# A change to a kernel

A Trainium2 kernel in Tile. Each change is traced through the code before it is run; then its result is given, and at the end why.

## The inputs

From the reference program:

~~~python
D_MODEL = 1024
BATCH = 1
SEQ = 256
DEPTH = 1
GRID_W = 64
CTX_LEN = 256
HG_DIM = 128
HG_WIDTH = D_MODEL // 2
HG_HEADS = HG_WIDTH // HG_DIM
MLP_WIDTH = D_MODEL - HG_WIDTH
MLP_HEADS = 4
MLP_DIM = MLP_WIDTH // MLP_HEADS
MLP_CHUNK = 128
SCAN_CHUNK = 32
MIX_WIDTH = HG_WIDTH + MLP_WIDTH
PROJ_WIDTH = 5 * HG_WIDTH + 2 * MLP_WIDTH
D_FF = 2816
CONV_W = 3
EPS = 1e-6
PLE_DIM = 256
BRANCH_WIDTH = D_MODEL // 2
N_BRANCH = 3
FOX_HEAD_DIM = 64
FOX_HEADS = BRANCH_WIDTH // FOX_HEAD_DIM
FOX_WIDTH = FOX_HEADS * FOX_HEAD_DIM
FOX_BLOCK = 128
SC_WIDTH = BRANCH_WIDTH
SC_KERNEL = 3
DN_HEAD_DIM = 128
DN_HEADS = BRANCH_WIDTH // DN_HEAD_DIM
DN_WIDTH = DN_HEADS * DN_HEAD_DIM
DN_CONV = 4
DN_CHUNK = 64
D_FF_2 = 128 * ((8 * D_MODEL // 3 + 127) // 128)
FFN_CONV = 3
IN_SIZES = (3 * FOX_WIDTH, FOX_HEADS, 3 * SC_WIDTH, 3 * DN_WIDTH, DN_HEADS, DN_HEADS, DN_WIDTH, N_BRANCH * D_MODEL)
IN_WIDTH = sum(IN_SIZES)
_drawn_inputs = setup_inputs
def setup_inputs(seed=0):
    out = dict(first_inputs(seed))
    for name, value in second_inputs(seed + 1).items():
        if name != "x":
            out[name + "_2"] = value
    return out
def setup_inputs(seed=0):
    import zlib
    import numpy as np
    out = dict(_drawn_inputs(seed))
    spreads = {}
    factors = {'ctx': 8.0,
     'c_ctx': 8.0,
     'hg_norm': 2.909,
     'sgu_norm_g': 2.85,
     'sgu_norm_b': 8.0,
     'b_spatial': 2.812,
     'conv_b': 8.0,
     'g_mix_2': 2.927,
     'fox_q_gain_2': 132.15,
     'fox_k_gain_2': 200.0,
     'dn_norm_gain_2': 34.179,
     'g_ffn_2': 14.934,
     'g_ple_2': 200.0,
     'w_ple_gate_2': 24.336,
     'p_2': 8.0,
     'b_fox_f_2': 6.396,
     'w_ple_2': 8.0}
    for name, (base, spread) in spreads.items():
        noise = np.random.default_rng([zlib.crc32(name.encode()), seed]).standard_normal(out[name].shape)
        drawn = base * np.exp(spread * noise) if base else spread * noise
        out[name] = __import__('jax').numpy.asarray(drawn.astype(out[name].dtype))
    for name, factor in factors.items():
        out[name] = (out[name] * factor).astype(out[name].dtype)
    return out
~~~

## The kernel

This version passes the check below. Parts that the changes do not touch are left out, as marked.

~~~python
from itertools import chain
import numpy as np
import concourse.bass as bass
from concourse import mybir
F32 = mybir.dt.float32
F32R = mybir.dt.float32r
I32 = mybir.dt.int32
AF = mybir.ActivationFunctionType
ALU = mybir.AluOpType
AX = mybir.AxisListType
PSUM = bass.MemoryType.PSUM
EPS = 1e-6
NEG = -(2.0 ** 127)
HD = 128 ** -0.5
def view(a, dims):
    return bass.AP(a.tensor, a.offset, [list(a.ap[0])] + [list(d) for d in dims])
def bcol(a, n):
    return view(a, [[0, n]])
VEC = {}
_n = 0
for _name, _w in (
    ("c", 8), ("c_ctx", 8), ("norm_mix", 8), ("b_ada", 48), ("norm_ffn", 8), ("hg_norm", 4),
    ("conv_b", 22), ("conv_w", 198), ("norm_final", 8), ("g_mix", 8), ("g_ffn", 8), ("g_ple", 8),
    ("fox_q", 1), ("fox_k", 1), ("dn_gain", 1), ("sc_conv", 12), ("dn_conv", 48), ("ffn_conv", 132),
):
    VEC[_name] = _n
    _n += _w
# ... lines 28 to 51 stand in the diff
        for _ in g:
            pass
def interleave(main, fill, ratio=1.0):
    owed = 0.0
    alive = True
    for _ in main:
        owed += ratio
        while alive and owed >= 1.0:
            owed -= 1.0
            alive = next(fill, StopIteration) is not StopIteration
    for _ in fill:
        pass
class Net:
    def __init__(self, tc, A, out, dbg=None):
        self.tc, self.nc, self.A, self.out, self.dbg = tc, tc.nc, A, out, dbg or {}
    def dump(self, name, ap):
        if name in self.dbg:
            self.nc.sync.dma_start(self.dbg[name], ap)
    def plan_weights(self):
# ... lines 71 to 82 stand in the diff
        for j in range(4):
            add(("out1", j), A["w_out1"][j])
        for j in range(22):
            add(("up1", j), A["w_up1"][j])
        for j in range(11):
            add(("down1", j), A["w_down1"][j])
        for j in range(20):
            if j == 4:
                add(("in2s", 0), A["w_in2s"][0])
            add(("in2", j), A["w_in2"][j])
        for t in range(2):
            for half in range(2):
                for j in range(2):
                    add(("in2", 20 + 4 * t + 2 * half + j), A["w_in2"][20 + 4 * t + 2 * half + j])
                add(("br2", 2 * t + half), A["w_br2"][2 * t + half])
        for j in range(28, 32):
            add(("in2", j), A["w_in2"][j])
        for j in (4, 5):
            add(("br2", j), A["w_br2"][j])
        for j in range(4):
            add(("o2", j), A["w_o2"][j])
        for j in range(22):
            add(("up2", j), A["w_up2"][j])
        for j in range(11):
            add(("down2", j), A["w_down2"][j])
        add(("ple", 0), A["w_ple"][0])
        for j in range(4):
            add(("pg", j), A["w_pg"][j])
        self.plan = plan
        self.loaded, self.ready, self.used = 0, 0, 0
        self.raw, self.split = {}, {}
        self.by_pool = {("up1", j) for j in range(22)}
        self.also = {}
        self.place = {}
    def _load(self):
        key, ap, _ = self.plan[self.loaded]
        n = ap.shape[1]
        t = self.place.pop(key)() if key in self.place else self.wraw.tile([128, n], F32, tag="raw", name="raw")
        self.nc.sync.dma_start(t[:], ap)
        self.raw[key] = t
        self.loaded += 1
        for dst, src in self.also.pop(key, ()):
            self.nc.sync.dma_start(dst, src)
    def _split(self):
# ... lines 127 to 130 left out
        if sp:
            raw = self.raw.pop(key)
            parts = []
            if key[0] == "in2s":
                both = self.whi.tile([128, 8, 2, 16], F32R, tag="hi", name="both")
                src = raw[:].rearrange("p (k c) -> p k c", k=8)
                self.hilo(both[:, :, 0], both[:, :, 1], src)
                parts, n = both[:].rearrange("p k a c -> p k (a c)"), 0
# ... lines 139 to 142 left out
                hi = whi.tile([128, c.stop - at], F32R, tag="hi", name="hi")
# ... lines 144 to 150 left out
    def weights(self, key, look=1):
        assert self.plan[self.used][0] == key, (self.plan[self.used][0], key)
        self.used += 1
        while self.ready < min(self.used + look, len(self.plan)):
            self._split()
        while self.loaded < min(self.used + (10 if self.used < 8 else 4), len(self.plan)):
            self._load()
        return self.split.pop(key) if self.plan[self.used - 1][2] else self.raw.pop(key)
    def mm3(self, ps, wh, wl, xh, xl, start, stop):
        mm = self.nc.tensor.matmul
        mm(ps, wh, xh, start=start, stop=False)
        mm(ps, wl, xh, start=False, stop=False)
        mm(ps, wh, xl, start=False, stop=stop)
    @staticmethod
    def block(parts, i):
        c = slice(i % 8 * 128, i % 8 * 128 + 128)
        return [t[:, c] for t in parts[i // 8]]
# ... lines 168 to 172 left out
    def product(self, ps, parts, b0, K, xh, xl, tok=slice(0, 256)):
        for k in range(K):
            wh, wl = self.block(parts, b0 + k)
            self.mm3(ps, wh, wl, xh[:, k, tok], xl[:, k, tok], k == 0, k == K - 1)
    def panel(self, key, xh, xl, look=1):
        parts = self.weights(key, look)
        ps = self.pm.tile([128, 2, 256], F32, tag="mm", name="ps")
        for m in range(2):
            self.product(ps[:, m], parts, 8 * m, 8, xh, xl)
        return ps
    def pair(self, i, cols=256):
        return [self.hp.tile([128, 8, cols], F32R, tag=f"h{i}{p}", name=f"h{i}{p}") for p in "hl"]
# ... lines 185 to 187 left out
    def two_wide(self, keys, xh, xl, n, mid):
        parts = [self.weights(key, 2 - i) for i, key in enumerate(keys)]
        ps = [[self.pm.tile([128, n], F32, tag="mm", name="psw") for _ in range(2)] for _ in keys]
        for k in range(4):
            for p, t in zip(parts, ps):
                for m in range(2):
                    wh, wl = self.block(p, 8 * m + k)
                    self.mm3(t[m][:], wh, wl, xh[:, k], xl[:, k], k == 0, False)
        mid()
        for p, t in zip(parts, ps):
            for m in range(2):
                for k in range(4, 8):
                    wh, wl = self.block(p, 8 * m + k)
                    self.mm3(t[m][:], wh, wl, xh[:, k], xl[:, k], False, k == 7)
        return ps
    def two_panels(self, keys, xh, xl, mid=None):
        parts = [self.weights(key, 2 - i) for i, key in enumerate(keys)]
        ps = [self.pm.tile([128, 2, 256], F32, tag="mm", name="ps") for _ in keys]
        for k in range(4):
            for p, t in zip(parts, ps):
                for m in range(2):
                    wh, wl = self.block(p, 8 * m + k)
                    self.mm3(t[:, m], wh, wl, xh[:, k], xl[:, k], k == 0 and m == 0, False)
        if mid is not None:
            mid()
        for p, t in zip(parts, ps):
            for m in range(2):
                for k in range(4, 8):
                    wh, wl = self.block(p, 8 * m + k)
                    self.mm3(t[:, m], wh, wl, xh[:, k], xl[:, k], False, k == 7 and m == 1)
        return ps
    def panels(self, name, n, xh, xl):
        first = self.two_panels([(name, 0), (name, 1)], xh, xl)
        for j in range(n):
            yield j, first[j] if j < 2 else self.panel((name, j), xh, xl)
    def tokens(self, parts, xh, xl, b):
        ps = self.pm.tile([128, 256], F32, tag="mm", name="psv")
        t = slice(b * 128, b * 128 + 128)
        for k in range(8):
            wh, wl = self.rows_of(parts, k, 256)
            self.mm3(ps[:], xh[:, k, t], xl[:, k, t], wh, wl, k == 0, k == 7)
        return ps
    def rsqrt(self, r, x, n):
        nc = self.nc
        c = r.shape[1]
        v, t = (self.small.tile([128, c], F32, tag=t, name=t) for t in ("rv", "rt"))
# ... lines 234 to 242 left out
    def table(self, func, after):
        t = self.small.tile([128, 1], F32, tag="tbl", name="tbl")
        self.nc.scalar.activation(t[:], after, func, bias=self.eps[:], scale=0.0)
    def token_sums(self, acc):
        st = self.pc.tile([128, 2], F32, tag="ch", name="st")
        for b in range(2):
            self.nc.tensor.matmul(st[:, b : b + 1], acc[:, b * 128 : b * 128 + 128], self.ones[:, 0:1], start=True, stop=True)
        return st
    def rstd(self, acc, n):
# ... lines 252 to 264 stand in the diff
        nc = self.nc
        dg = self.small.tile([128, 256], F32, tag="diag", name="dg", bufs=1)
        for b in range(2):
            nc.vector.tensor_scalar(dg[:, b * 128 : b * 128 + 128], self.eye, cols[:, b : b + 1], None, ALU.mult)
        ps = self.pc.tile([128, 256], F32, tag="ch", name="bc")
        nc.tensor.matmul(ps[:], self.ones, dg[:], start=True, stop=True)
        return ps
    def square_add(self, acc, x, first, gain=1.0):
        nc = self.nc
        if first:
            nc.scalar.activation(acc, x, AF.Square, scale=gain)
        else:
            sq = self.small.tile([128, 256], F32, tag="sq", name="sq")
            nc.scalar.activation(sq[:], x, AF.Square, scale=gain)
            nc.vector.tensor_tensor(acc, acc, sq[:], ALU.add)
# ... lines 280 to 288 stand in the diff
                self.hilo(hh[:, k], hl[:, k], h[:])
            else:
                sh = shift[:, k : k + 1]
                nc.scalar.activation(hh[:, k], h[:], AF.Identity, bias=sh)
                nc.vector.scalar_tensor_tensor(hl[:, k], h[:], sh, hh[:, k].bitcast(F32), ALU.add, ALU.subtract)
    def build(self):
        tc, nc, A = self.tc, self.nc, self.A
        from contextlib import ExitStack
        with ExitStack() as es:
            pool = lambda name, bufs, **kw: es.enter_context(tc.tile_pool(name=name, bufs=bufs, **kw))
            self.cpool = pool("cst", 1)
            self.wraw, self.whi, self.wlo = pool("wraw", 3), pool("whi", 4), pool("wlo", 4)
            self.small = pool("small", 2)
            self.res = pool("res", 2)
            self.hp = pool("h", 1)
            self.extra = None
            self.pm, self.pc = pool("pm", 4, space=PSUM), pool("pc", 4, space=PSUM)
            self.plan_weights()
            vec = self.cpool.tile([128, NV], F32, name="vec")
            nc.scalar.dma_start(vec[:], A["vec"])
            self.V = lambda name, n, at=0: vec[:, VEC[name] + at : VEC[name] + at + n]
# ... lines 310 to 317 stand in the diff
            self.lev = lambda n: cst[:, CST["lev"] + 128 * n : CST["lev"] + 128 * n + 128]
            self.ind = cst[:, CST["ind"] : CST["ind"] + 64]
            self.fold = cst[:, CST["fold"] : CST["fold"] + 16]
            self.eps = self.cpool.tile([128, 1], F32, name="eps")
            nc.vector.memset(self.eps[:], EPS)
            self.rows = self.cpool.tile([128, NR], F32, name="rows")
            self.also["in1", 6] = [(self.rows[:], A["rows"])]
            self.mod = self.cpool.tile([128, 48], F32, name="mod")
# ... lines 326 to 328 left out
            with tc.tile_pool(name="ple", bufs=1) as P, tc.tile_pool(name="plew", bufs=2) as W2:
                p = P.tile([128, 2, 256], F32, name="p")
                nc.scalar.dma_start(p[:].rearrange("p k t -> p (k t)"), A["pT"])
# ... lines 332 to 336 left out
    def mixer1(self, x):
        tc, nc, A, V = self.tc, self.nc, self.A, self.V
        ctxp = tc.tile_pool(name="mix1", bufs=1)
        P = ctxp.__enter__()
        work = tc.tile_pool(name="mix1w", bufs=2)
        W2 = work.__enter__()
        ctx = P.tile([128, 8, 256], F32, tag="ctx", name="ctx")
        self.also["in1", 0] = [(ctx[:].rearrange("p k t -> p (k t)"), A["ctxT"])]
        sgu = P.tile([128, 1024], F32, name="sgu")
# ... lines 346 to 362 stand in the diff
                w = self.weights(("ada", 8 * g + k))
                for j in range(4):
                    nc.tensor.matmul(ps[32 * j : 32 * j + 32], cs[:, k], w[:, 512 * j : 512 * j + 512],
                                     start=k == 0, stop=k == 7, tile_position=(0, 32 * j))
                if k < 7:
# ... lines 368 to 407 stand in the diff
                nc.scalar.activation(K[:, d, c], ps[:, 0:256], AF.Sigmoid, scale=-1.0)
                fc = W2.tile([128, 256], F32, tag="fc", name="fc")
                nc.scalar.activation(fc[:], ps[:, 256:512], AF.Sigmoid)
                nc.scalar.activation(Kc[:, d, c], ps[:, 256:512], AF.Sigmoid, scale=-1.0)
                if d == 0:
                    rev = view(fc[:, 255:256], [[-1, 256]])
                    nc.vector.tensor_tensor_scan(rev, rev, rev, 1.0, ALU.mult, ALU.min)
                    nc.vector.tensor_tensor(Kc[:, d, at : at + 255], Kc[:, d, at : at + 255], fc[:, 1:256], ALU.mult)
# ... lines 416 to 424 stand in the diff
            nc.vector.scalar_tensor_tensor(q, ps[:].rearrange("p a b -> p (a b)"), HD,
                                           sg[:].rearrange("p a b -> p (a b)"), ALU.mult, ALU.mult)
        def values(j, dst, blocks, func):
            parts = self.weights(("in1", j))
            half = (j % 2) * 256
# ... lines 430 to 441 stand in the diff
            q = qt[:, at : at + 512]
            sg = S[:, 4 * g : 4 * g + 4]
            mul = lambda o, a, b: nc.vector.tensor_tensor(o, a, b, ALU.mult)
            ksum = W2.tile([128, 512], F32, tag="w", name="ksum", bufs=5)
            nc.vector.tensor_tensor(ksum[:], K[:, 0, at : at + 512], K[:, 1, at : at + 512], ALU.add)
            ps = self.pc.tile([128, 4, 128], F32, tag="ch", name="pss")
# ... lines 448 to 450 left out
            mul(sg, ps[:], view(self.eye, [[0, 4], [1, 128]]))
            mul(Q[:, 0, at : at + 512], q, f[:, 1])
            mul(Q[:, 1, at : at + 512], q, f[:, 0])
            yield
            tot = [f[:, 0], f[:, 1]]
            for n in range(8):
# ... lines 457 to 459 left out
                nc.scalar.copy(view(kx[:, 0:1], [[2 * B, nb], [B, 2], [1, B]]),
                               view(K[:, 0, at : at + 1], [[2 * B, nb], [1024 + B, 2], [1, B]]))
                ps = self.pc.tile([128, 4, 128], F32, tag="ch", name="pss")
                for i in range(4):
                    if n < 7:
                        qa = view(Q[:, 0, at + 128 * i : at + 128 * i + 1], [[2 * B, 64 // B], [1024 + B, 2], [1, B]])
                    elif i % 2 == 0:
                        qa = Q[:, 1, at + 128 * i + 128 : at + 128 * i + 256]
                    else:
                        qa = Q[:, 0, at + 128 * i - 128 : at + 128 * i]
                    nc.tensor.matmul(ps[:, i], kx[:, i * 128 : i * 128 + 128], qa, start=True, stop=True)
                if n < 7:
                    nc.vector.copy_predicated(sg, view(self.lev(n), [[0, 4], [1, 128]]).bitcast(I32), ps[:])
                else:
                    nc.scalar.copy(Sx[g], ps[:])
                two = lambda a, second: view(a[:, (B if second else 0) : (B if second else 0) + 1], [[2 * B, nb], [1, B]])
                one = lambda a, second: view(a[:, (1 if second else 0) : (1 if second else 0) + 1], [[2, nb], [0, B]])
                qf, qb = Q[:, 1, at : at + 512], Q[:, 0, at : at + 512]
                kf, kb = K[:, 0, at : at + 512], K[:, 1, at : at + 512]
                mul(two(qf, 1), two(qf, 1), one(tot[0], 0))
                mul(two(qb, 0), two(qb, 0), one(tot[1], 1))
                if n < 7:
# ... lines 482 to 484 left out
                    for d in range(2):
                        t = W2.tile([128, nb], F32, tag=f"tot{n}", name="tot")
                        mul(t[:], view(tot[d][:, 0:1], [[2, nb]]), view(tot[d][:, 1:2], [[2, nb]]))
                        new.append(t[:])
# ... lines 489 to 491 left out
        def outputs(g):
            st = self.pc.tile([128, 2, 2], F32, tag="ch", name="ost")
            for h in (2 * g, 2 * g + 1):
                at = h * 256
                sc = W2.tile([128, 2, 256], F32, tag="w", name="sc", bufs=5)
                ps = self.pc.tile([128, 2, 256], F32, tag="ch", name="psc")
                for b in range(2):
                    c = slice(at + b * 128, at + b * 128 + 128)
                    nc.tensor.matmul(ps[:, b], Kc[:, 0, c], Q[:, 1, at : at + 256], start=True, stop=False)
                    nc.tensor.matmul(ps[:, b], Kc[:, 1, c], Q[:, 0, at : at + 256], start=False, stop=True)
                nc.scalar.copy(sc[:], ps[:])
                v = lambda b: vt[:, b, h * 128 : h * 128 + 128]
                po = self.pc.tile([128, 256], F32, tag="ch", name="po")
                nc.tensor.matmul(po[:], v(2), sc[:, 0], start=True, stop=False)
                nc.tensor.matmul(po[:], v(3), sc[:, 1], start=False, stop=False)
                nc.tensor.matmul(po[:, 0:128], v(0), S[:, 2 * h], start=False, stop=False)
                nc.tensor.matmul(po[:, 128:256], v(0), Sx[g][:, 2 * (h % 2)], start=False, stop=False)
                nc.tensor.matmul(po[:, 0:128], v(1), Sx[g][:, 2 * (h % 2) + 1], start=False, stop=False)
                nc.tensor.matmul(po[:, 128:256], v(1), S[:, 2 * h + 1], start=False, stop=True)
                nc.scalar.copy(oT[g][:, h % 2], po[:])
                sq = self.small.tile([128, 256], F32, tag="sq", name="sq")
                nc.scalar.activation(sq[:], po[:], AF.Square)
                for b in range(2):
                    nc.tensor.matmul(st[:, h % 2, b : b + 1], sq[:, b * 128 : b * 128 + 128], self.ones[:, 0:1], start=True, stop=True)
                yield
            self.head_sums[g] = st
        def heads(g):
            st = self.head_sums[g]
            r = self.small.tile([128, 4], F32, tag="rstd4", name="r4")
            self.rsqrt(r[:], st[:].rearrange("p h b -> p (h b)"), 128)
            for i in range(2):
                h = 2 * g + i
                o = oT[g][:, i]
                nc.vector.tensor_tensor(o, o, sz[:, h], ALU.mult)
# ... lines 526 to 532 stand in the diff
            sg = W2.tile([128, 2, 256], F32, tag="w", name="sg", bufs=5)
            nc.scalar.activation(sg[:], ps[:], AF.Sigmoid)
            for m in range(2):
                nc.vector.scalar_tensor_tensor(sz[:, 2 * g + m], ps[:, m], V("hg_norm", 1, 2 * g + m), sg[:, m], ALU.mult, ALU.mult)
        gv = P.tile([128, 2, 512], F32, name="gv")
        ug = P.tile([128, 4, 256], F32, name="ug")
        def ugates(j):
            ps = self.panel(("in1", j), hh, hl)
            nc.scalar.activation(ug[:, 2 * (j - 10) : 2 * (j - 10) + 2], ps[:], AF.Gelu)
        mh, ml = self.pair(1)
        def spatial():
            for b in range(2):
# ... lines 545 to 560 left out
                ps = self.pc.tile([128, 4, 128], F32, tag="ch", name="psz")
                for h in range(4):
                    nc.tensor.matmul(ps[:, h], y[:, h * 128 : h * 128 + 128], wsp[:, h], start=True, stop=False)
                    nc.tensor.matmul(ps[:, h], self.ones[0:1], bsp[0:1, h * 128 : h * 128 + 128], start=False, stop=True)
# ... lines 565 to 569 left out
        def more(j):
            for _ in range(self.ada_after[j]):
                next(later)
        def fill():
# ... lines 574 to 582 left out
            for j in (12, 13):
                for _ in range(2):
                    next(sp, None)
                zgates(j)
                yield
        def fill0():
            queries(3)
            more(3)
            yield
            for j in (4, 5):
                gates(j)
                more(j)
                yield
            for j in (6, 7):
                values(j, vt, 4, AF.Copy)
                more(j)
                yield
        def main1():
            o = outputs(0)
            for i, _ in enumerate(gla(1)):
                if i % 4 == 1:
                    next(o, None)
# ... lines 605 to 614 stand in the diff
        interleave(gla(0), fill0(), 0.6)
        interleave(main1(), fill(), 0.4)
        for g in range(2):
            heads(g)
        self.dump("mod", self.mod[:, 16:48])
        x1 = self.res.tile([128, 8, 256], F32, tag="x", name="x1")
        acc = self.small.tile([128, 256], F32, tag="acc", name="acc", bufs=2)
        A2 = self.small.tile([128, 8], F32, tag="A2", name="A2", bufs=1)
        nc.vector.scalar_tensor_tensor(A2[:], self.mod[:, 32:40], 1.0, V("norm_ffn", 8), ALU.add, ALU.mult)
        g = self.pair(0, 258)
        sh = view(self.mod[:, 24:25], [[1, 8], [0, 2]])
        nc.scalar.copy(g[0][:, :, 256:258], sh)
        nc.vector.tensor_tensor(g[1][:, :, 256:258], sh, g[0][:, :, 256:258].bitcast(F32), ALU.subtract)
        for j, ps in self.panels("out1", 4, mh, ml):
            for m in range(2):
                i = 2 * j + m
                nc.vector.scalar_tensor_tensor(x1[:, i], ps[:, m], self.mod[:, 16 + i : 17 + i], x[:, i], ALU.mult, ALU.add)
                self.square_add(acc[:], x1[:, i], i == 0)
# ... lines 633 to 635 left out
        self.acc, self.g, self.A2 = acc, g, A2
        self.dump("x1", x1[:])
# ... lines 638 to 640 left out
    def head_norm(self, o, s, hh, hl):
        nc = self.nc
        st = self.pc.tile([4, 256], F32, tag="ch", name="hst")
        for h in range(4):
            sq = self.small.tile([128, 256], F32, tag="sq", name="sq")
            nc.scalar.activation(sq[:], o[h], AF.Square)
            nc.tensor.matmul(st[:], self.ind[:, 15 - h : 19 - h], sq[:], start=h == 0, stop=h == 3)
        r = self.small.tile([4, 256], F32, tag="hrs", name="hrs", bufs=1)
# ... lines 649 to 654 left out
        for h in range(4):
            bc = self.pc.tile([128, 256], F32, tag="ch", name="hbc")
            nc.tensor.matmul(bc[:], bcol(self.pick[:, h : h + 1], 128), self.rr[:], start=True, stop=True)
            t = self.small.tile([128, 256], F32, tag="h", name="h")
            nc.vector.tensor_tensor(t[:], o[h], bc[:], ALU.mult)
            self.hilo(hh[:, h], hl[:, h], t[:])
    def ffn1(self, x1):
        tc, nc, V = self.tc, self.nc, self.V
        x2 = self.res.tile([128, 8, 256], F32, tag="x", name="x2")
        with (tc.tile_pool(name="ffn1", bufs=1) as P, tc.tile_pool(name="ffn1w", bufs=2) as W2,
# ... lines 665 to 668 left out
            def gated(j, a, g, ba=None):
                g = g.rearrange("p (r c) -> p r c", r=4)
                acc = W2.tile([128, 4, 64], F32, tag="cacc", name="cacc")
# ... lines 672 to 690 left out
            hh, hl = self.pair(1)
            bcs = []
# ... lines 693 to 696 left out
            bc = bcs[0]
# ... lines 698 to 710 left out
            acc = [self.small.tile([128, 256], F32, tag="acc", name="acc", bufs=2) for _ in range(2)]
            gain = self.small.tile([128, 8], F32, tag="A2", name="gain2", bufs=1)
# ... lines 713 to 721 left out
        self.acc, self.g, self.gain, self.extra = acc, g, gain, None
        return x2
    def between(self, x2):
        nc, V = self.nc, self.V
# ... lines 726 to 733 left out
        def finish():
            t = self.small.tile([128, 2], F32, tag="rt", name="rt")
            self.rsqrt_of(r[:], v1, t)
            bc = self.spread(r)
# ... lines 738 to 741 left out
    def down(self, key, ah, al):
        parts = None
        for m in range(8):
            ps = self.pm.tile([128, 256], F32, tag="mm", name="psd")
            for k in range(22):
                b = 22 * m + k
                if b % 16 == 0:
                    parts = self.weights((key, b // 16))
                wh, wl = self.block(parts, b % 16)
                self.mm3(ps[:], wh, wl, ah[:, k], al[:, k], k == 0, k == 21)
            yield m, ps
    def mixer2(self, x2):
        tc, nc, A, V = self.tc, self.nc, self.A, self.V
        rows = self.rows
        ctxp = tc.tile_pool(name="mix2", bufs=1)
        P = ctxp.__enter__()
        work = tc.tile_pool(name="mix2w", bufs=2)
        W2 = work.__enter__()
        mul = lambda o, a, b: nc.vector.tensor_tensor(o, a, b, ALU.mult)
        qk_panels = self.panels("in2", 4, *self.g)
        first = next(qk_panels)
        x, both, finish = self.between(x2)
        hh, hl = self.pair(1)
# ... lines 765 to 778 left out
        st = self.pc.tile([16, 256], F32, tag="ch", name="fst")
        for j, ps in chain([first], qk_panels):
# ... lines 781 to 788 left out
        ps = self.pm.tile([32, 256], F32, tag="mm", name="pss")
# ... lines 790 to 792 left out
        fs = W2.tile([32, 256], F32, tag="w", name="fs", bufs=7)
        nc.scalar.copy(fs[:], ps[:])
        pt = self.pm.tile([128, 2, 16], F32, tag="mm", name="pst")
# ... lines 796 to 832 left out
            b = self.pc.tile([128, 256], F32, tag="ch", name="fbc")
# ... lines 834 to 836 left out
        vt = P.tile([128, 2, 512], F32, name="vt")
        for j in (4, 5):
            parts = self.weights(("in2", j))
# ... lines 840 to 848 left out
        dst_ = self.pc.tile([8, 256], F32, tag="ch", name="dst")
# ... lines 850 to 868 left out
            b = self.pc.tile([128, 256], F32, tag="ch", name="dbc")
# ... lines 870 to 875 left out
        def fox():
# ... lines 877 to 879 left out
            def scores(h):
                hp, hf = divmod(h, 2)
# ... lines 882 to 886 left out
                ps = self.pc.tile([128, 384], F32, tag="ch", name="fps")
# ... lines 888 to 908 left out
                pT = self.pc.tile([128, 384], F32, tag="ch", name="pT")
# ... lines 910 to 913 left out
            def outs(h):
                pq = turned.pop(h)
                rw = slice(64 * (h % 2), 64 * (h % 2) + 64)
                if h % 2 == 0:
                    done["py"] = self.pc.tile([128, 256], F32, tag="ch", name="py")
# ... lines 919 to 940 left out
        mm = nc.tensor.matmul
        def delta_scores(h):
# ... lines 943 to 946 left out
            ps = self.pc.tile([128, 384], F32, tag="ch", name="dps")
# ... lines 948 to 955 left out
            pk = self.pc.tile([128, 384], F32, tag="ch", name="pk")
# ... lines 957 to 962 left out
            pq = self.pc.tile([128, 384], F32, tag="ch", name="pq")
# ... lines 964 to 966 left out
            pv = self.pc.tile([128, 2, 128], F32, tag="ch", name="pv")
# ... lines 968 to 970 left out
        def delta_inverse(g):
            s = slice(4 * g, 4 * g + 4)
            rep4 = lambda a: view(a, [[0, 4], [1, 128]])
            for n in range(7):
                py = self.pc.tile([128, 4, 128], F32, tag="ch", name="iy")
# ... lines 976 to 987 left out
                    pz = self.pc.tile([128, 4, 128], F32, tag="ch", name="iz")
                    for i in range(4):
                        mm(pz[:, i], XT[:, 4 * g + i], Y[:, i], start=True, stop=True)
                pt = self.pc.tile([128, 4, 128], F32, tag="ch", name="it")
# ... lines 992 to 998 left out
            ps = lambda: self.pc.tile([128, 4, 128], F32, tag="ch", name="pu")
# ... lines 1000 to 1014 left out
                po = self.pc.tile([128, 256], F32, tag="ch", name="dpo")
# ... lines 1016 to 1040 left out
        def branch(t):
            yh, yl = done[("sc", "fox", "dn")[t]]
            if t == 0:
                mgt.append(P.tile([128, 8, 256], F32, tag="sc", name="mg"))
            mg = mgt[0]
            gates = []
            if t == 2:
                gates = done["gates"]
            for half in range(2):
                if t < 2:
                    gates = []
                    for j in range(2):
                        yield from gate(20 + 4 * t + 2 * half + j, gates)
                parts = self.weights(("br2", 2 * t + half))
                for pr in range(2):
                    ps = self.pm.tile([128, 2, 256], F32, tag="mm", name="psb")
# ... lines 1057 to 1117 left out
        for _ in branch(2):
# ... lines 1119 to 1122 left out
        acc = self.small.tile([128, 256], F32, tag="acc", name="acc", bufs=2)
        g = self.pair(0)
        for j, ps in self.panels("o2", 4, gh, gl):
# ... lines 1126 to 1132 left out
        self.acc, self.g = acc, g
# ... lines 1134 to 1137 left out
    def ffn2(self, x3):
        tc, nc, V = self.tc, self.nc, self.V
        x4 = self.res.tile([128, 8, 256], F32, tag="x", name="x4")
        with (tc.tile_pool(name="ffn2", bufs=1) as P, tc.tile_pool(name="ffn2w", bufs=2) as W2):
# ... lines 1142 to 1155 left out
            hh, hl = self.pair(1)
            bcs = []
# ... lines 1158 to 1161 left out
            bc = bcs[0]
# ... lines 1163 to 1169 left out
            acc = self.small.tile([128, 256], F32, tag="acc", name="acc", bufs=2)
# ... lines 1171 to 1178 left out
        self.dump("x4", x4[:])
        return x4
    def ple(self, x4, P, W2, ph, pl):
        tc, nc, A, V = self.tc, self.nc, self.A, self.V
        pw = P.tile([128, 8, 256], F32, name="pw")
        parts = self.weights(("ple", 0), 2)
        for j in range(4):
            ps = self.pm.tile([128, 2, 256], F32, tag="mm", name="psp")
            for m in range(2):
                self.product(ps[:, m], parts, 2 * (2 * j + m), 2, ph, pl)
            nc.scalar.copy(pw[:, 2 * j : 2 * j + 2], ps[:])
        bc = self.factor(self.acc, AF.Sigmoid)
        for j, ps in self.panels("pg", 4, *self.g):
            s = slice(2 * j, 2 * j + 2)
            t = W2.tile([128, 2, 256], F32, tag="sgp", name="sgp")
            nc.vector.tensor_tensor(t[:], ps[:], view(bc[:], [[0, 2], [1, 256]]), ALU.mult)
# ... lines 1195 to 1198 left out
def arrays_of(i):
    i = {k: np.asarray(v) for k, v in i.items()}
    def fm(v):
        return v.reshape(-1, 128).T
    def act(a):
        t, n = a.shape
        return a.T.reshape(n // 128, 128, t).transpose(1, 0, 2).reshape(128, -1)
    def panels(w, cols=256, moving=()):
        k, n = w.shape
        p = w.reshape(k // 128, 128, n // cols, cols // 128, 128).transpose(2, 1, 3, 0, 4).reshape(n // cols, 128, -1)
        p = np.ascontiguousarray(p)
        for j in moving:
            p[j] = w[:, j * cols : j * cols + cols].reshape(k // 128, 128, cols).transpose(1, 0, 2).reshape(128, -1)
        return p
    def down(w):
        return w.reshape(22, 128, 8, 128).transpose(2, 0, 1, 3).reshape(11, 16, 128, 128).transpose(0, 2, 1, 3).reshape(11, 128, -1)
    def taps(w):
        t, n = w.shape
        return w.reshape(t, n // 128, 128).transpose(2, 1, 0).reshape(128, -1)
    f = 2816
    two = lambda v: np.concatenate([v, v])[:, None]
    vec = {
        "c": fm(i["c"][0]), "c_ctx": fm(i["c_ctx"]), "norm_mix": fm(i["norm_mix"][0]), "b_ada": fm(i["b_ada"][0]),
        "norm_ffn": fm(i["norm_ffn"][0]), "hg_norm": fm(i["hg_norm"][0]), "conv_b": fm(i["conv_b"][0]),
        "conv_w": taps(i["conv_w"][0].reshape(9, f)), "norm_final": fm(i["norm_final"]), "g_mix": fm(i["g_mix_2"][0]),
        "g_ffn": fm(i["g_ffn_2"][0]), "g_ple": fm(i["g_ple_2"][0]), "fox_q": two(i["fox_q_gain_2"][0]),
        "fox_k": two(i["fox_k_gain_2"][0]), "dn_gain": fm(i["dn_norm_gain_2"][0]), "sc_conv": taps(i["sc_conv_w_2"][0]),
        "dn_conv": taps(i["dn_conv_w_2"][0]), "ffn_conv": taps(i["ffn_conv_w_2"][0]),
    }
    row = lambda v: np.broadcast_to(v[None, :], (128, v.size))
# ... lines 1229 to 1234 stand in the diff
    at = [0]
    for n in (1536, 8, 1536, 1536, 4, 4, 512, 3072):
        at.append(at[-1] + n)
    col = lambda n: w2[:, at[n] : at[n + 1]]
    gates = col(7).reshape(1024, 3, 1024)[:, [1, 0, 2]].reshape(1024, 3072)
    w_in2 = np.concatenate([col(0), col(3), col(2), col(6), gates], axis=1)
    w_in2s = np.concatenate([col(1), col(5), col(4)], axis=1)
    br = np.concatenate([panels(i["w_branch_2"][0, n], 512) for n in (1, 0, 2)])
    a = {
        "vec": np.concatenate([vec[k] for k in VEC], axis=1), "cst": constants(),
# ... lines 1245 to 1251 stand in the diff
        "w_ple": panels(i["w_ple_2"][0], 1024), "w_pg": panels(i["w_ple_gate_2"][0], 256),
    }
    return {k: np.ascontiguousarray(v) for k, v in a.items()}
def kernel(**inputs):
    import concourse.bacc as _bacc
    import concourse.tile as _tile
    from concourse.bass_utils import run_bass_kernel_spmd as _run
# ... lines 1259 to 1265 left out
    return np.ascontiguousarray(r.results[0]["outT"].transpose(3, 1, 2, 0).reshape(1, 256, 1024))
~~~

## The check

Each version is built for the chip and then run in the instruction-level simulator with its race detector on. The run must end, and the outputs must be finite and agree with the reference within bounds. A version can fail by a data race, a semaphore race, a deadlock, NaN or inf, wrong values, a read of memory that it has not written, or a refusal by the build. The simulator fills memory that was never written with NaN and refuses most reads of bytes that still belong to an earlier tile. Tile gives a tile its slot at its first write; tiles of one tag take their slots in the order in which the code first writes them, while other ready work may be reordered; a deadlock over slots is found when the kernel is built.

## Change 1, to the kernel above

~~~diff
--- before.py
+++ after.py
@@ -28,24 +28,24 @@
 NV = _n
 ROW = {"b_fox": 0, "dt": 8, "a_log": 12}
 NR = 16
-CST = {"eye": 0, "ones": 128, "low": 256, "triu": 384, "lev": 512, "ind": 1408, "fold": 1472}
-NC = 1472 + 16
+CST = {"eye": 0, "ones": 128, "fold": 256, "low": 272, "triu": 400, "lev": 528, "ind": 1424}
+NC = 1424 + 64
 def constants():
     r = np.arange(128)
     t = np.zeros((128, NC), np.float32)
-    t[:, 0:128] = np.eye(128)
-    t[:, 128:256] = 1.0
-    t[:, 256:384] = r[:, None] > r[None, :]
-    t[:, 384:512] = r[:, None] <= r[None, :]
+    at = lambda name, n=128, i=0: t[:, CST[name] + i : CST[name] + i + n]
+    at("eye")[:] = np.eye(128)
+    at("ones")[:] = 1.0
+    at("fold", 16)[:] = r[:, None] % 16 == np.arange(16)[None, :]
+    at("low")[:] = r[:, None] > r[None, :]
+    at("triu")[:] = r[:, None] <= r[None, :]
     for n in range(7):
         b = 1 << n
-        t[:, 512 + 128 * n : 640 + 128 * n] = (r[:, None] // (2 * b) == r[None, :] // (2 * b)) & (
-            r[:, None] // b != r[None, :] // b
-        )
-    t[:, 1408 + 15] = 1.0
-    t[:64, 1408 + 32 + 15] = 1.0
-    t[64:, 1408 + 32 + 16] = 1.0
-    t[:, 1472:1488] = r[:, None] % 16 == np.arange(16)[None, :]
+        at("lev", 128, 128 * n)[:] = (r[:, None] // (2 * b) == r[None, :] // (2 * b)) & (r[:, None] // b != r[None, :] // b)
+    ind = at("ind", 64)
+    ind[:, 15] = 1.0
+    ind[:64, 47] = 1.0
+    ind[64:, 48] = 1.0
     return t
 def run_all(*gens):
     for g in gens:
@@ -71,12 +71,13 @@
         A, plan = self.A, []
         def add(key, ap, split=True):
             plan.append((key, ap, split))
-        for j in range(8):
-            add(("ada", j), A["w_ada"][j], False)
         ada = iter(range(8, 24))
         self.ada_after = [0, 2, 2, 1, 2, 2, 2, 1, 1, 1, 1, 1, 0, 0]
         for j, n in enumerate(self.ada_after):
             add(("in1", j), A["w_in1"][j])
+            if j == 1:
+                for i in range(8):
+                    add(("ada", i), A["w_ada"][i], False)
             for _ in range(n):
                 i = next(ada)
                 add(("ada", i), A["w_ada"][i], False)
@@ -252,13 +253,13 @@
         r = self.small.tile([128, 2], F32, tag="rstd", name="r")
         self.rsqrt(r[:], self.token_sums(acc)[:], n)
         return r
-    def factor(self, acc, func=None):
+    def factor(self, acc, func=None, to=None):
         r = self.rstd(acc, 1024)
         if func is not None:
             self.table(func, r[:, 0:1])
-        return self.keep(self.spread(r))
-    def keep(self, ps):
-        t = self.small.tile([128, 256], F32, tag="bcs", name="bcs", bufs=1)
+        return self.keep(self.spread(r), to)
+    def keep(self, ps, t=None):
+        t = t or self.small.tile([128, 256], F32, tag="bcs", name="bcs", bufs=1)
         self.nc.scalar.copy(t[:], ps[:])
         return t
     def spread(self, cols):
@@ -280,9 +281,9 @@
     def hilo(self, hi, lo, x, by=None):
         self.nc.scalar.copy(hi, x)
         (by or self.nc.vector).tensor_tensor(lo, x, hi.bitcast(F32), ALU.subtract)
-    def norm_split(self, x, bc, gain, hh, hl, shift=None):
+    def norm_split(self, x, bc, gain, hh, hl, shift=None, ks=range(8)):
         nc = self.nc
-        for k in range(8):
+        for k in ks:
             h = self.small.tile([128, 256], F32, tag="h", name="h")
             nc.vector.scalar_tensor_tensor(h[:], x[:, k], gain[:, k : k + 1], bc[:], ALU.mult, ALU.mult)
             if shift is None:
@@ -310,8 +311,8 @@
             x = self.res.tile([128, 8, 256], F32, tag="x", name="x")
             nc.scalar.dma_start(x[:].rearrange("p k t -> p (k t)"), A["xT"])
             cst = self.cpool.tile([128, NC], F32, name="cst")
-            nc.scalar.dma_start(cst[:, 0:256], A["cst"][:, 0:256])
-            self.also["in1", 1] = [(cst[:, 256:NC], A["cst"][:, 256:NC])]
+            nc.scalar.dma_start(cst[:, 0:272], A["cst"][:, 0:272])
+            self.also["ada", 7] = [(cst[:, 272:NC], A["cst"][:, 272:NC])]
             C = lambda name, n=128: cst[:, CST[name] : CST[name] + n]
             self.eye, self.ones, self.low, self.triu = C("eye"), C("ones"), C("low"), C("triu")
             self.ones_low = C("ones", 256)
@@ -346,17 +347,32 @@
         wsp = P.tile([128, 4, 128], F32, name="wsp")
         bsp = P.tile([1, 512], F32, name="bsp")
         self.also["in1", 5] = [(sgu[:], A["sgu"]), (wsp[:].rearrange("p h q -> p (h q)"), A["w_sp"]), (bsp[:], A["b_sp"])]
-        for k, (p, tag) in enumerate(zip([self.hp] * 4 + [P] * 3, ("h0h", "h0l", "h1h", "h1l", "K", "Kc", "vt"))):
-            self.place["ada", k] = lambda p=p, tag=tag: p.tile([128, 2048], F32, tag=tag, name="ada0")
+        for k, tag in enumerate(("K", "Kc", "vt")):
+            self.place["ada", k] = lambda tag=tag: P.tile([128, 2048], F32, tag=tag, name="ada0")
         cs = P.tile([128, 8, 32], F32, name="cs")
         nc.vector.memset(cs[:], 0.0)
         nc.scalar.activation(cs[:, :, 0], V("c", 8), AF.Silu)
         nc.scalar.activation(cs[:, :, 1], V("c_ctx", 8), AF.Silu)
-        def stats(t):
+        def stats(t, to=None):
             acc = self.small.tile([128, 256], F32, tag="acc", name="acc")
             for k in range(8):
                 self.square_add(acc[:], t[:, k], k == 0)
-            return self.factor(acc)
+            return self.factor(acc, None, to)
+        def ada0(t):
+            w = self.weights(("ada", t))
+            ps = self.pc.tile([128, 256], F32, tag="ch", name="psa")
+            for k in range(8):
+                j = 32 * (k % 4)
+                nc.tensor.matmul(ps[j : j + 32], cs[:, k], w[:, 256 * k : 256 * k + 256], start=k < 4, stop=k >= 4, tile_position=(0, j))
+            r = W2.tile([128, 256], F32, tag="w", name="adar", bufs=5)
+            nc.scalar.copy(r[:], ps[:])
+            pt = self.pc.tile([128, 2, 2], F32, tag="ch", name="pta")
+            for m in range(2):
+                nc.tensor.matmul(pt[:, m], r[:, 128 * m : 128 * m + 128], self.fold[:, 0:2], start=True, stop=True)
+            nc.vector.tensor_tensor(view(modc[:, 0, t : t + 1], [[16, 2], [8, 2]]), view(pt[:, 0, 0:1], [[1, 2], [2, 2]]),
+                                    view(V("b_ada", 1, t), [[0, 2], [8, 2]]), ALU.add)
+            a = view(A1[:, 0, t : t + 1], [[8, 2]])
+            nc.vector.scalar_tensor_tensor(a, view(modc[:, 0, 8 + t : 9 + t], [[16, 2]]), 1.0, bcol(V("norm_mix", 1, t), 2), ALU.add, ALU.mult)
         def ada(g):
             ps = self.pm.tile([128, 512], F32, tag="mm", name="psa")
             for k in range(8):
@@ -368,40 +384,27 @@
                     yield
             r = W2.tile([128, 512], F32, tag="w", name="adar", bufs=5)
             nc.scalar.copy(r[:], ps[:])
-            pt = self.pc.tile([128, 4, 4, 2], F32, tag="ch", name="pta")
+            pt = self.pc.tile([128, 4, 4], F32, tag="ch", name="pta")
             for m in range(4):
-                nc.tensor.matmul(pt[:, m], r[:, 128 * m : 128 * m + 128], view(self.eye, [[32, 4], [1, 2]]), start=True, stop=True)
-            for s in range(2 if g == 0 else 1):
-                dst = modc[:, s] if g == 0 else self.mod[:, 16 * g : 16 * g + 16]
-                nc.vector.tensor_tensor(dst.rearrange("p (j m) -> p m j", j=4), pt[:, :, :, s],
-                                        V("b_ada", 16, 16 * g).rearrange("p (j m) -> p m j", j=4), ALU.add)
+                nc.tensor.matmul(pt[:, m], r[:, 128 * m : 128 * m + 128], view(self.eye, [[32, 4]]), start=True, stop=True)
+            nc.vector.tensor_tensor(self.mod[:, 16 * g : 16 * g + 16].rearrange("p (j m) -> p m j", j=4), pt[:],
+                                    V("b_ada", 16, 16 * g).rearrange("p (j m) -> p m j", j=4), ALU.add)
             yield
         modc = P.tile([128, 2, 16], F32, name="modc")
-        first = ada(0)
-        next(first)
-        bcx = stats(x)
-        run_all(first)
         A1 = P.tile([128, 2, 8], F32, name="A1")
-        for s in range(2):
-            nc.vector.scalar_tensor_tensor(A1[:, s], modc[:, s, 8:16], 1.0, V("norm_mix", 8), ALU.add, ALU.mult)
-        self.dump("modc", modc[:])
         hh, hl = self.pair(0)
         hc, lc = self.pair(1)
-        self.norm_split(x, bcx, A1[:, 0], hh, hl, modc[:, 0, 0:8])
-        fs = [P.tile([128, 2, 512], F32, tag=f"f{g}", name="f") for g in range(2)]
-        K = P.tile([128, 2, 1024], F32, tag="K", name="K")
-        Kc = P.tile([128, 2, 1024], F32, tag="Kc", name="Kc")
-        Q = P.tile([128, 2, 1024], F32, tag="ctx", name="Q")
-        qt = P.tile([128, 1024], F32, tag="qt", name="qt")
-        vt = P.tile([128, 4, 512], F32, tag="vt", name="vt")
-        def gates(j):
+        def gates(j, tiles=None):
             g, d = j // 3, j % 3 - 1
             f = fs[g]
-            parts = self.weights(("in1", j))
+            parts = self.weights(("in1", j)) if tiles is None else None
             for m in range(2):
-                ps = self.pm.tile([128, 512], F32, tag="mm", name="psf")
-                self.product(ps[:, 0:256], parts, 8 * m, 8, hh, hl)
-                self.product(ps[:, 256:512], parts, 8 * m, 8, hc, lc)
+                if tiles is None:
+                    ps = self.pm.tile([128, 512], F32, tag="mm", name="psf")
+                    self.product(ps[:, 0:256], parts, 8 * m, 8, hh, hl)
+                    self.product(ps[:, 256:512], parts, 8 * m, 8, hc, lc)
+                else:
+                    ps = tiles[m]
                 at = (2 * g + m) * 256
                 c = slice(at, at + 256)
                 nc.scalar.activation(f[:, d, m * 256 : m * 256 + 256], ps[:, 0:256], AF.Sigmoid)
@@ -416,9 +419,9 @@
                 else:
                     nc.vector.tensor_tensor_scan(fc[:], fc[:], fc[:], 1.0, ALU.mult, ALU.min)
                     nc.vector.tensor_tensor(Kc[:, d, at + 1 : at + 256], Kc[:, d, at + 1 : at + 256], fc[:, 0:255], ALU.mult)
-        def queries(j):
+        def queries(j, ps=None):
             g = j // 3
-            ps = self.panel(("in1", j), hh, hl)
+            ps = ps or self.panel(("in1", j), hh, hl)
             sg = W2.tile([128, 2, 256], F32, tag="w", name="sg", bufs=5)
             nc.scalar.activation(sg[:], ps[:], AF.Sigmoid)
             q = qt[:, g * 512 : g * 512 + 512]
@@ -430,12 +433,6 @@
             for b in range(blocks):
                 ps = self.tokens(parts, hh, hl, b) if b < 2 else self.tokens(parts, hc, lc, b - 2)
                 nc.scalar.activation(dst[:, b, half : half + 256], ps[:], func)
-        S = P.tile([128, 8, 128], F32, name="S")
-        Sx, oT = [], []
-        for g in range(2):
-            so = P.tile([128, 8, 128], F32, tag=f"f{g}", name="so")
-            Sx.append(so[:, 0:4])
-            oT.append(so[:, 4:8].rearrange("p (h b) t -> p h (b t)", h=2))
         def gla(g):
             at = g * 512
             f = fs[g]
@@ -526,7 +523,6 @@
                 bc = self.spread(r[:, 2 * i : 2 * i + 2])
                 nc.vector.tensor_tensor(o, o, bc[:], ALU.mult)
                 self.hilo(mh[:, 4 + h], ml[:, 4 + h], o)
-        sz = P.tile([128, 4, 256], F32, tag="qt", name="sz")
         def zgates(j):
             g = j - 12
             ps = self.panel(("in1", j), hh, hl)
@@ -605,10 +601,41 @@
                 yield
             yield from o
             yield from outputs(1)
-        queries(0)
-        self.norm_split(ctx, stats(ctx), A1[:, 1], hc, lc, modc[:, 1, 0:8])
+        bcx = stats(x)
+        pq, pf = self.weights(("in1", 0), 2), self.weights(("in1", 1))
+        bcc = stats(ctx, W2.tile([128, 256], F32, tag="fc", name="bcc"))
+        ps_q = self.pm.tile([128, 2, 256], F32, tag="mm", name="ps")
+        ps_f = [self.pm.tile([128, 512], F32, tag="mm", name="psf") for _ in range(2)]
+        ada0(0)
+        for k in range(8):
+            if k < 7:
+                ada0(k + 1)
+            self.norm_split(x, bcx, A1[:, 0], hh, hl, modc[:, 0, 0:8], [k])
+            self.norm_split(ctx, bcc, A1[:, 1], hc, lc, modc[:, 1, 0:8], [k])
+            for m in range(2):
+                wh, wl = self.block(pq, 8 * m + k)
+                self.mm3(ps_q[:, m], wh, wl, hh[:, k], hl[:, k], k == 0 and m == 0, k == 7 and m == 1)
+            for m in range(2):
+                wh, wl = self.block(pf, 8 * m + k)
+                self.mm3(ps_f[m][:, 0:256], wh, wl, hh[:, k], hl[:, k], k == 0, False)
+                self.mm3(ps_f[m][:, 256:512], wh, wl, hc[:, k], lc[:, k], False, k == 7)
+        self.dump("modc", modc[:])
+        fs = [P.tile([128, 2, 512], F32, tag=f"f{g}", name="f") for g in range(2)]
+        K = P.tile([128, 2, 1024], F32, tag="K", name="K")
+        Kc = P.tile([128, 2, 1024], F32, tag="Kc", name="Kc")
+        Q = P.tile([128, 2, 1024], F32, tag="ctx", name="Q")
+        qt = P.tile([128, 1024], F32, tag="qt", name="qt")
+        vt = P.tile([128, 4, 512], F32, tag="vt", name="vt")
+        S = P.tile([128, 8, 128], F32, name="S")
+        Sx, oT = [], []
+        for g in range(2):
+            so = P.tile([128, 8, 128], F32, tag=f"f{g}", name="so")
+            Sx.append(so[:, 0:4])
+            oT.append(so[:, 4:8].rearrange("p (h b) t -> p h (b t)", h=2))
+        sz = P.tile([128, 4, 256], F32, tag="qt", name="sz")
+        queries(0, ps_q)
         later = chain(ada(1), ada(2))
-        gates(1)
+        gates(1, ps_f)
         more(1)
         gates(2)
         more(2)
@@ -1229,6 +1256,9 @@
     rows = [i["b_fox_f_2"][0], i["dn_dt_bias_2"][0], i["dn_a_log_2"][0]]
     sgu = [i["sgu_norm_g"][0], i["sgu_norm_b"][0]]
     w_in1 = panels(i["w_in"][0], 256, (4, 5, 12, 13))[[6, 0, 2, 7, 1, 3, 4, 5, 12, 13, 10, 11, 8, 9]]
+    wa = i["w_ada"][0].reshape(8, 128, 3, 2048)
+    w_ada = np.concatenate([wa[:, :, 0].reshape(8, 128, 2, 8, 128).transpose(3, 1, 0, 2, 4).reshape(8, 128, 2048),
+                            wa[:, :, 1:].transpose(2, 0, 1, 3).reshape(16, 128, 2048)])
     up1 = i["w_up"][0].reshape(1024, 2, 22, 128).transpose(0, 2, 1, 3).reshape(1024, 2 * f)
     up2 = i["w_up_2"][0].reshape(1024, 2, 22, 128).transpose(0, 2, 1, 3).reshape(1024, 2 * f)
     w2 = i["w_in_2"][0]
@@ -1245,7 +1275,7 @@
         "rows": np.concatenate([row(v) for v in rows], axis=1), "sgu": np.concatenate([row(v) for v in sgu], axis=1),
         "xT": act(i["x"][0]), "ctxT": act(i["ctx"][0]), "pT": act(i["p_2"][0, 0]),
         "w_sp": i["w_spatial"][0].transpose(2, 0, 1).reshape(128, 512), "b_sp": i["b_spatial"][0].reshape(1, 512),
-        "w_ada": i["w_ada"][0].reshape(8, 128, 3, 2048).transpose(2, 0, 1, 3).reshape(24, 128, 2048), "w_in1": w_in1, "w_out1": panels(i["w_out"][0][np.r_[512:1024, 0:512]]),
+        "w_ada": w_ada, "w_in1": w_in1, "w_out1": panels(i["w_out"][0][np.r_[512:1024, 0:512]]),
         "w_up1": panels(up1, 256), "w_down1": down(i["w_down"][0]), "w_in2": panels(w_in2, 256, (4, 5)),
         "w_in2s": w_in2s.reshape(8, 128, 16).transpose(1, 0, 2).reshape(1, 128, 128),
         "w_br2": br, "w_o2": panels(i["w_o_2"][0], 256), "w_up2": panels(up2, 256), "w_down2": down(i["w_down_2"][0]),
~~~

### Trace

1. The hunks, in order.
- `CST`/`constants`: `fold` moves to 256:272, `low` 272, `triu` 400, `lev` 528, `ind` 1424; NC stays 1488.
- `plan_weights`: the order becomes in1 0, in1 1, ada 0..7, ada 8, 9, in1 2.
- `factor`/`keep`: optional target tile. `norm_split`: `ks` argument.
- `build`: first `cst` DMA covers 0:272; the rest hangs on `also["ada", 7]`.
- `place`: only ada 0..2 are placed (tags K, Kc, vt); ada 3..7 go to `wraw` (3 slots).
- New `ada0(t)`: PSUM `psa` [128,256] and `pta` [128,2,2], tag "ch"; `r` in tag "w"; writes `modc`, `A1`.
- `ada(g)`: `pt` becomes [128,4,4]; only g = 1, 2.
- `gates`/`queries` accept ready PSUM tiles; tile declarations move down.
- New prologue: `bcc` in tag "fc", `ps_q` and two `ps_f` in "mm", k-loop.
- Host: `w_ada[0:8]` relaid.

2. Constants. `lev` ends at 528 + 896 = 1424, `ind` at 1488. `ind[:64, 47]` is the old 32+15, `ind[64:, 48]` the old 32+16. `C("ones", 256)` now spans ones 128:256, fold 256:272 and 112 columns of `low`, where before it was exactly ones followed by low. The kept line `self.ones_low = C("ones", 256)` is not altered by the diff. Does anything read it? No printed line does; any reader sits in the left-out mixer2 lines. Its name and width say ones|low, so a reader would get fold in columns 128:144 and `low` shifted right by 16. That gives finite but wrong values. The suspicion stays open, with a defect visible in the definition.

3. `fold` timing. `ada0(0)` reads `self.fold[:, 0:2]` = cst 256:258, inside the first DMA `cst[:, 0:272]`. `low`, `lev`, `ind` arrive after the ada 7 load, traced during the prologue (step 4), ahead of `gla`, which reads `lev`. Written before read.

4. Load order. `stats(x)` is traced first. `weights(("in1",0), 2)`: used = 1, ready runs to 3 (in1 0, in1 1, ada 0). The head of `_split` is left out. Loads run to plan index 10: in1 0, in1 1, ada 0..7, ada 8. The `ctx` DMA follows in1 0 on the sync queue, before `stats(ctx, ...)` is traced. Raw slots: in1 0, in1 1 and ada 3 take the three; ada 4 needs in1 0 released, which the split does; ada 5 needs in1 1's; ada 6 needs ada 3 released, that is `ada0(3)`'s matmuls.

5. Does `ada0(3)` depend on anything behind ada 6? It needs `cs`, ada 3, the "ch" slots and a "w" slot. "ch" has 4 banks: `st` and `bc` of both stats are released after `rsqrt` and `keep`; each `ada0` takes two and frees them by the copy and the add. "w" has 5 slots, `r` is freed by the `pt` matmuls. Nothing there waits on a later load. ada 7 waits on `ada0(4)`, ada 8 on `ada0(5)`. `weights(("in1",1))` loads ada 9, waiting on `ada0(6)`; `ada0(0)` (used = 3) loads in1 2, waiting on `ada0(7)`; later loads (ada 10, 11, in1 3, ...) wait on in1 2's split and `ada(1)`. `ada0(5)` has used = 8, so its window drops to 4 and no load is added. The chain only points forward.

6. hi/lo slots. `whi` and `wlo` have 4 slots; `block` indexes `parts[i // 8]`, so a panel is two parts, and `pq` plus `pf` hold all four until k = 7. At `ada0(7)` used = 10, ready to 11: ada 8, unsplit. in1 2 (index 12) is split at the `weights` call for ada 9 inside `more(1)`, after the loop. No split instruction sits in front of the loop's work, so no cycle forms.

7. "mm" slots: `ps_q`, `ps_f[0]`, `ps_f[1]` take three of four banks; `ada(1)`'s `psa` takes the fourth; `gates(2)` waits for `queries` and `gates(1)` to release. `more(1)`, `more(2)` leave `psa` open over four k-steps while three banks rotate, enough for the two of `gates(2)`.

8. `ada0` accumulation. k = 0..3 write quadrants 0, 32, 64, 96 with `start`; k = 4..7 add onto the same quadrants. The Trainium skill, PSUM — Partial Sum Buffer, states that a first matmul clears the bits only in the quadrants it writes, so the four groups are independent. All 128 partitions are written (M = 32 each), so `copy(r[:], ps[:])` reads no unwritten byte. These are column tiles in one bank, not row tiles.

9. Fold. Row 32j + s holds partial sum j for s = 0 (c), s = 1 (c_ctx). `fold[:, 0]` picks rows with r % 16 == 0: 0, 32, 64, 96 plus 16, 48, 80, 112, which are zero because `cs` columns 2..31 are memset to 0. So `pt[:, m, s]` is the full sum. Host: `wa[:, :, 0]` as [k, p, m, t, c] transposed (3,1,0,2,4) gives [t, p, k, m, c], so `w[:, 256k : 256k+256]` is shift chunk t (m = 0) and scale chunk t (m = 1). Output view [[16,2],[8,2]] is (s, m) at modc[s, t + 8m]; `pt` view [[1,2],[2,2]] is (s, m) at 2m + s; bias [[0,2],[8,2]] is b_ada[t + 8m]. For t = 7: modc[1, 15], b_ada[15]. `A1[:, s, t]` = (modc[s, 8+t] + 1) · norm_mix[t]. One PSUM input per instruction; indices agree.

10. The k-loop. `norm_split` for k reads `A1[:, s, k]` and `modc[:, s, k]`, written by `ada0(k)` one trip earlier. `ps_q`: `start` only at k = 0, m = 0; m = 1's first matmul finds clear bits in columns 256:512 and overwrites. `ps_f[m]`: one `start` per bank, the second half likewise overwrites first. Both use disjoint columns under a single first matmul, the idiom that works.

11. `bcc` in tag "fc" (2 slots, [128,256]) is written by `keep` while `bcx` holds the single "bcs" slot; it is released after k = 7, before `fc` tiles need a second slot. `t or ...` and `ps or ...` take the truth value of a tile object; its definition is not printed.

12. Shared tags. K, Kc, vt are first written after `ada0(0..2)` have read their slots. `Q` in tag "ctx" is written in `gla`, after the last `norm_split(ctx, ...)`. `mh, ml = self.pair(1)` is now called between `hc, lc` and their first write, but `hc` is still written first. `fs` is now declared before `so`, `qt` before `sz`, matching write order. Closures resolve `fs`, `K`, `qt` at call time, after assignment.

13. `ada(g)`: `view(self.eye, [[32, 4]])` picks row 32j, giving `pt[:, m, j]` = column 512j + 128m, chunk 4j + m, matching "(j m)". The yield count is 8 per group, and `ada_after` sums to 16.

14. Weighing. Slots, banks, accumulation flags and the new layouts close. The one defect in printed lines is step 2: `fold` was inserted between `ones` and `low` while `self.ones_low = C("ones", 256)` kept its span. All those bytes are loaded, so no unwritten read or NaN follows directly; a reader would compute with a wrong mask on every schedule. The reader is not printed, which leaves room for a pass if the name is unused. The forecast is wrong values.

Verdict before the run: it gives wrong values (chance of passing: 22 in 100).

### Result

The version passed the check.

## Why change 1 passed

A near version deadlocked:

~~~text
DeadlockException: Deadlock detected!
Tile bcs_251 (needed by I-252, InstTensorCopy from kernel.py::263) is waiting for a slot of tag 'bcs' (without tag= or offset=, a tile's tag is its name) of pool 'small' (bufs=1); all of that tag's slots are held by bcs_167.
Tile hi_624 (needed by I-626, InstTensorCopy from kernel.py::146) is waiting for a slot of tag 'hi' (without tag= or offset=, a tile's tag is its name) of pool 'whi' (bufs=4); all of that tag's slots are held by hi_172, hi_176, hi_182, hi_186.
[cut]
~~~

From that version to this one (the hunks that bear on the fault; 4 others are left out):

~~~diff
--- before.py
+++ after.py
@@ -254,11 +254,11 @@
         self.rsqrt(r[:], self.token_sums(acc)[:], n)
         return r
-    def factor(self, acc, func=None):
+    def factor(self, acc, func=None, to=None):
         r = self.rstd(acc, 1024)
         if func is not None:
             self.table(func, r[:, 0:1])
-        return self.keep(self.spread(r))
-    def keep(self, ps):
-        t = self.small.tile([128, 256], F32, tag="bcs", name="bcs", bufs=1)
+        return self.keep(self.spread(r), to)
+    def keep(self, ps, t=None):
+        t = t or self.small.tile([128, 256], F32, tag="bcs", name="bcs", bufs=1)
         self.nc.scalar.copy(t[:], ps[:])
         return t
@@ -354,9 +354,9 @@
         nc.scalar.activation(cs[:, :, 0], V("c", 8), AF.Silu)
         nc.scalar.activation(cs[:, :, 1], V("c_ctx", 8), AF.Silu)
-        def stats(t):
+        def stats(t, to=None):
             acc = self.small.tile([128, 256], F32, tag="acc", name="acc")
             for k in range(8):
                 self.square_add(acc[:], t[:, k], k == 0)
-            return self.factor(acc)
+            return self.factor(acc, None, to)
         def ada0(t):
             w = self.weights(("ada", t))
@@ -617,5 +604,5 @@
         bcx = stats(x)
         pq, pf = self.weights(("in1", 0), 2), self.weights(("in1", 1))
-        bcc = stats(ctx)
+        bcc = stats(ctx, W2.tile([128, 256], F32, tag="fc", name="bcc"))
         ps_q = self.pm.tile([128, 2, 256], F32, tag="mm", name="ps")
         ps_f = [self.pm.tile([128, 512], F32, tag="mm", name="psf") for _ in range(2)]
~~~

The tightest place is the new k-loop, which alternates `self.norm_split(x, bcx, ...)` and `self.norm_split(ctx, bcc, ...)`, so both factors stay live from k = 0 to k = 7. By default `keep` takes tag "bcs" with `bufs=1`. The line that keeps this right is `bcc = stats(ctx, W2.tile([128, 256], F32, tag="fc", name="bcc"))`, passed through `to` into `keep(self, ps, t=None)`. Tag "fc" has 2 slots and no other user until `gates`.

The near version had `bcc = stats(ctx)`. Its message shows `bcs_251` (`bcc`, numbered after the four `hi` tiles of the `weights` line), needed by I-252, the copy in `keep`, waiting for the slot held by `bcs_167` (`bcx`, numbered before them). The check's rule closes the cycle: tiles of one tag are first written in code order. The "h" tile for `x` at k = 1 follows the one for `ctx` at k = 0, which needs `bcc`; `bcc` needs `bcx` released, which needs k = 7. The `hi_624` line is likely a consequence: `pq` and `pf` hold all four `whi` slots until the loop ends. That deadlock was found at build, so no program existed.

In the original kernel `bcx` had its last read before `stats(ctx)` was called, so one slot sufficed.

The shifted `ones_low` span remains in this version and did not break the check; its readers, if any, are not printed.

On a chip. No chip run of this version is shown, and a pass in the simulator leaves that open.

The trace in hindsight. Step 14 went wrong: "a reader would compute with a wrong mask on every schedule... The forecast is wrong values." Step 2's count is right (ones 128:256, fold 256:272, 112 columns of `low`), and it admits "No printed line does" read it. Step 14 then forecast on a reader that step 2 had inferred from "name and width" alone. The only printed occurrence of `ones_low` is its definition, a slice of `cst` that emits no instruction, while steps 3 to 13 had closed every printed access. The printed lines therefore pointed to a pass, with `ones_low` as a remaining doubt. No run isolates whether it is used.

Step 11 found the line that matters but treated it in passing and did not follow the cycle that a second "bcs" tile would form.

Step 12's "now" is false: `mh, ml = self.pair(1)` already stood between `hc, lc` and their first write, and `fs` before `so`, `qt` before `sz`, in the original. The load, split and yield counts recount correctly.

To carry over. When a change interleaves two loops that ran one after the other, count the tiles of each `bufs=1` tag that are now live together and check that each has its own slot. A stale view over a relaid constant table is a fault only once something reads it, whether that reader is shown or not.
